# Sums of squares for the GDN key and query norms: matmul layout, added transpose step, and order of the key transposes

A Trainium2 kernel in raw Bass, reviewed for correctness before it was run.

## The reference

~~~python
import math
import jax
import jax.numpy as jnp
from jax import lax
import numpy as np
D_MODEL = 1024
BATCH = 1
SEQ = 512
DEPTH = 1
FOX_HEADS = 4
FOX_HEAD_DIM = D_MODEL // 16
RET_HEADS = 4
RET_HEAD_DIM = D_MODEL // 16
GDN_HEADS = 4
GDN_HEAD_DIM = D_MODEL // 8
FOX_WIDTH = FOX_HEADS * FOX_HEAD_DIM
RET_WIDTH = RET_HEADS * RET_HEAD_DIM
GDN_WIDTH = GDN_HEADS * GDN_HEAD_DIM
D_MIX = FOX_WIDTH + RET_WIDTH + GDN_WIDTH
Q_BLOCK = 128
RET_CHUNK = 128
GDN_CHUNK = 64
CONV_WIDTH = 4
RET_ANGLE_BASE = 10000.0
N_GROUPS = 4
EXPERTS_PER_GROUP = 8
TOP_K_EXPERTS = 2
EXPERT_FF = D_MODEL // 4
NORM_EPS = 1e-6
IN_SPLITS = (FOX_WIDTH, FOX_WIDTH, FOX_WIDTH, FOX_HEADS,
             RET_WIDTH, RET_WIDTH, RET_WIDTH, RET_WIDTH,
             GDN_WIDTH, GDN_WIDTH, GDN_WIDTH, GDN_WIDTH, GDN_HEADS, GDN_HEADS)
D_IN = sum(IN_SPLITS)
kernel_name = "hybrid_fox_retnet_gdn_hmoe"
F32 = jnp.float32
def rms_norm(x, w):
    xf = x.astype(F32)
    y = xf * lax.rsqrt(jnp.mean(xf * xf, axis=-1, keepdims=True) + NORM_EPS)
    return (y * w.astype(F32)).astype(x.dtype)
def head_rms(t):
    return t * lax.rsqrt(jnp.mean(t * t, axis=-1, keepdims=True) + NORM_EPS)
def l2_normalize(t):
    return t * lax.rsqrt(jnp.sum(t * t, axis=-1, keepdims=True) + NORM_EPS)
def split_columns(y):
    cuts = np.cumsum(IN_SPLITS)[:-1].tolist()
    return jnp.split(y, cuts, axis=-1)
def to_heads(t, n_heads):
    b, s, _ = t.shape
    return t.reshape(b, s, n_heads, -1).transpose(0, 2, 1, 3)
def merge_heads(t):
    b, h, s, d = t.shape
    return t.transpose(0, 2, 1, 3).reshape(b, s, h * d)
def rotary(t, pos):
    d = t.shape[-1]
    inv = 1.0 / (RET_ANGLE_BASE ** jnp.linspace(0.0, 1.0, d // 2, dtype=F32))
    ang = pos[:, None] * inv[None, :]
    cos, sin = jnp.cos(ang), jnp.sin(ang)
    t1, t2 = t[..., : d // 2], t[..., d // 2:]
    return jnp.concatenate([t1 * cos - t2 * sin, t1 * sin + t2 * cos], axis=-1)
def fox_attention(q, k, v, log_f):
    b, h, s, d = q.shape
    scale = d ** -0.5
    c = jnp.cumsum(log_f, axis=-1)
    nb = s // Q_BLOCK
    qb = q.reshape(b, h, nb, Q_BLOCK, d).transpose(2, 0, 1, 3, 4)
    cb = c.reshape(b, h, nb, Q_BLOCK).transpose(2, 0, 1, 3)
    kpos = jnp.arange(s)
    def one_block(args):
        q_blk, c_blk, i = args
        logits = jnp.einsum("bhqd,bhkd->bhqk", q_blk, k) * scale + c_blk[..., None] - c[..., None, :]
        qpos = i * Q_BLOCK + jnp.arange(Q_BLOCK)
        logits = jnp.where(kpos[None, :] <= qpos[:, None], logits, -jnp.inf)
        p = jax.nn.softmax(logits, axis=-1)
        return jnp.einsum("bhqk,bhkd->bhqd", p, v)
    o = lax.map(one_block, (qb, cb, jnp.arange(nb)))
    return o.transpose(1, 2, 0, 3, 4).reshape(b, h, s, d)
def retention(q, k, v):
    b, h, s, dk = q.shape
    dv = v.shape[-1]
    C = RET_CHUNK
    n = s // C
    log_g = jnp.log1p(-jnp.exp2(-5.0 - jnp.arange(h, dtype=F32)))
    idx = jnp.arange(C, dtype=F32)
    rel = idx[:, None] - idx[None, :]
    dmat = jnp.where(rel[None] >= 0, jnp.exp(jnp.maximum(rel, 0.0)[None] * log_g[:, None, None]), 0.0)
    qc = q.reshape(b, h, n, C, dk)
    kc = k.reshape(b, h, n, C, dk)
    vc = v.reshape(b, h, n, C, dv)
    scores = jnp.einsum("bhnid,bhnjd->bhnij", qc, kc) * dmat[None, :, None]
    o_intra = jnp.einsum("bhnij,bhnjv->bhniv", scores, vc)
    k_w = kc * jnp.exp((C - 1 - idx)[None, :] * log_g[:, None])[None, :, None, :, None]
    chunk_kv = jnp.einsum("bhncd,bhncv->nbhdv", k_w, vc)
    chunk_decay = jnp.exp(C * log_g)[None, :, None, None]
    def step(state, kv):
        return state * chunk_decay + kv, state
    _, s_prev = lax.scan(step, jnp.zeros((b, h, dk, dv), F32), chunk_kv)
    q_w = qc * jnp.exp((idx + 1.0)[None, :] * log_g[:, None])[None, :, None, :, None]
    o_inter = jnp.einsum("bhncd,nbhdv->bhncv", q_w, s_prev)
    return (o_intra + o_inter).reshape(b, h, s, dv)
def causal_depthwise_conv(x, w):
    kw, ch = w.shape
    return lax.conv_general_dilated(
        x, w[:, None, :].astype(x.dtype), window_strides=(1,), padding=[(kw - 1, 0)],
        dimension_numbers=("NWC", "WIO", "NWC"), feature_group_count=ch)
def gated_delta_rule(q, k, v, g, beta):
    b, h, s, dk = q.shape
    dv = v.shape[-1]
    C = GDN_CHUNK
    n = s // C
    qc = (q * dk ** -0.5).reshape(b, h, n, C, dk)
    kc = k.reshape(b, h, n, C, dk)
    vc = v.reshape(b, h, n, C, dv)
    gc = jnp.cumsum(g.reshape(b, h, n, C), axis=-1)
    bc = beta.reshape(b, h, n, C, 1)
    idx = jnp.arange(C)
    incl = idx[:, None] >= idx[None, :]
    strict = idx[:, None] > idx[None, :]
    diff = gc[..., :, None] - gc[..., None, :]
    decay = jnp.where(incl, jnp.exp(jnp.where(incl, diff, 0.0)), 0.0)
    kb = kc * bc
    lower = jnp.where(strict, jnp.einsum("bhnid,bhnjd->bhnij", kb, kc) * decay, 0.0)
    a_mat = lower + jnp.eye(C, dtype=F32)
    rhs = jnp.concatenate([vc * bc, kb * jnp.exp(gc)[..., None]], axis=-1)
    sol = lax.linalg.triangular_solve(a_mat, rhs, left_side=True, lower=True, unit_diagonal=True)
    u0, w = sol[..., :dv], sol[..., dv:]
    attn = jnp.where(incl, jnp.einsum("bhnid,bhnjd->bhnij", qc, kc) * decay, 0.0)
    g_last = gc[..., -1]
    q_g = qc * jnp.exp(gc)[..., None]
    k_tail = kc * jnp.exp(g_last[..., None] - gc)[..., None]
    xs = (jnp.moveaxis(u0, 2, 0), jnp.moveaxis(w, 2, 0), jnp.moveaxis(attn, 2, 0),
          jnp.moveaxis(q_g, 2, 0), jnp.moveaxis(k_tail, 2, 0), jnp.moveaxis(g_last, 2, 0))
    def step(state, inp):
        u0_i, w_i, attn_i, q_i, k_i, gl_i = inp
        u = u0_i - jnp.einsum("bhcd,bhdv->bhcv", w_i, state)
        o = jnp.einsum("bhcd,bhdv->bhcv", q_i, state) + jnp.einsum("bhij,bhjv->bhiv", attn_i, u)
        state = state * jnp.exp(gl_i)[..., None, None] + jnp.einsum("bhcd,bhcv->bhdv", k_i, u)
        return state, o
    _, o = lax.scan(step, jnp.zeros((b, h, dk, dv), F32), xs)
    return jnp.moveaxis(o, 0, 2).reshape(b, h, s, dv)
def hybrid_mixer(h, w_in, fox_forget_bias, gdn_conv_w, gdn_a_log, gdn_dt_bias, gdn_norm_w, w_out):
    b, s, _ = h.shape
    y = jnp.einsum("bsd,dn->bsn", h, w_in)
    fq, fk, fv, ff, rq, rk, rv, rg, gq, gk, gv, gz, ga, gb = split_columns(y)
    log_f = jax.nn.log_sigmoid(ff.astype(F32) + fox_forget_bias.astype(F32)).transpose(0, 2, 1)
    o_fox = fox_attention(to_heads(fq, FOX_HEADS).astype(F32), to_heads(fk, FOX_HEADS).astype(F32),
                          to_heads(fv, FOX_HEADS).astype(F32), log_f)
    o_fox = merge_heads(o_fox)
    pos = jnp.arange(s, dtype=F32)
    rq_h = rotary(to_heads(rq, RET_HEADS).astype(F32), pos)
    rk_h = rotary(to_heads(rk, RET_HEADS).astype(F32), pos) * RET_HEAD_DIM ** -0.5
    o_ret = retention(rq_h, rk_h, to_heads(rv, RET_HEADS).astype(F32))
    o_ret = merge_heads(head_rms(o_ret)) * jax.nn.silu(rg.astype(F32))
    qkv = jnp.concatenate([gq, gk, gv], axis=-1).astype(F32)
    qkv = jax.nn.silu(causal_depthwise_conv(qkv, gdn_conv_w.astype(F32)))
    cq, ck, cv = jnp.split(qkv, [GDN_WIDTH, 2 * GDN_WIDTH], axis=-1)
    log_a = -jnp.exp(gdn_a_log.astype(F32)) * jax.nn.softplus(ga.astype(F32) + gdn_dt_bias.astype(F32))
    beta = jax.nn.sigmoid(gb.astype(F32))
    o_gdn = gated_delta_rule(l2_normalize(to_heads(cq, GDN_HEADS)), l2_normalize(to_heads(ck, GDN_HEADS)),
                             to_heads(cv, GDN_HEADS), log_a.transpose(0, 2, 1), beta.transpose(0, 2, 1))
    o_gdn = merge_heads(head_rms(o_gdn) * gdn_norm_w.astype(F32)) * jax.nn.silu(gz.astype(F32))
    mix = jnp.concatenate([o_fox, o_ret, o_gdn], axis=-1).astype(h.dtype)
    return jnp.einsum("bsm,md->bsd", mix, w_out).astype(h.dtype)
def hier_moe(h, rg_w, rg_b, re_w, re_b, w1, w3, w2):
    b, s, d = h.shape
    t = h.reshape(b * s, d)
    n_exp = N_GROUPS * EXPERTS_PER_GROUP
    grp_prob = jax.nn.softmax(jnp.einsum("td,dg->tg", t, rg_w).astype(F32) + rg_b.astype(F32), axis=-1)
    grp_p, grp_idx = lax.top_k(grp_prob, 1)
    exp_logits = jnp.einsum("td,dn->tn", t, re_w).astype(F32).reshape(-1, N_GROUPS, EXPERTS_PER_GROUP)
    exp_logits = exp_logits + re_b.astype(F32)
    sel = jnp.take_along_axis(exp_logits, grp_idx[:, :, None], axis=1)[:, 0]
    exp_p, exp_idx = lax.top_k(jax.nn.softmax(sel, axis=-1), TOP_K_EXPERTS)
    gate_w = grp_p * exp_p / jnp.sum(exp_p, axis=-1, keepdims=True)
    flat = grp_idx * EXPERTS_PER_GROUP + exp_idx
    gates = jnp.einsum("tk,tkn->tn", gate_w, jax.nn.one_hot(flat, n_exp, dtype=F32))
    gates = gates.reshape(-1, N_GROUPS, EXPERTS_PER_GROUP)
    out = jnp.zeros((t.shape[0], d), F32)
    for gi in range(N_GROUPS):
        a = jnp.einsum("td,edf->tef", t, w1[gi]).astype(F32)
        u = jnp.einsum("td,edf->tef", t, w3[gi]).astype(F32)
        hid = jax.nn.silu(a) * u * gates[:, gi, :, None]
        out = out + jnp.einsum("tef,efd->td", hid, w2[gi].astype(F32))
    return out.reshape(b, s, d).astype(h.dtype)
def setup_inputs(seed: int = 0) -> dict:
    key = jax.random.key(seed)
    ks = jax.random.split(key, 20)
    def nrm(k, shape, scale):
        return scale * jax.random.normal(k, shape, F32)
    x = jax.random.normal(ks[0], (BATCH, SEQ, D_MODEL), F32)
    norm1_w = 1.0 + nrm(ks[1], (DEPTH, D_MODEL), 0.02)
    w_in = nrm(ks[2], (DEPTH, D_MODEL, D_IN), D_MODEL ** -0.5)
    fox_forget_bias = jnp.linspace(1.0, 5.0, FOX_HEADS, dtype=F32)[None, :] + nrm(ks[3], (DEPTH, FOX_HEADS), 0.1)
    gdn_conv_w = nrm(ks[4], (DEPTH, CONV_WIDTH, 3 * GDN_WIDTH), CONV_WIDTH ** -0.5)
    gdn_a_log = jnp.log(jax.random.uniform(ks[5], (DEPTH, GDN_HEADS), F32, 1.0, 16.0))
    dt = jnp.exp(jax.random.uniform(ks[6], (DEPTH, GDN_HEADS), F32, math.log(1e-3), math.log(0.1)))
    gdn_dt_bias = dt + jnp.log(-jnp.expm1(-dt))
    gdn_norm_w = 1.0 + nrm(ks[7], (DEPTH, GDN_HEAD_DIM), 0.02)
    w_out = nrm(ks[8], (DEPTH, D_MIX, D_MODEL), D_MIX ** -0.5)
    norm2_w = 1.0 + nrm(ks[9], (DEPTH, D_MODEL), 0.02)
    router_group_w = nrm(ks[10], (DEPTH, D_MODEL, N_GROUPS), D_MODEL ** -0.5)
    router_group_b = nrm(ks[11], (DEPTH, N_GROUPS), 0.01)
    router_expert_w = nrm(ks[12], (DEPTH, D_MODEL, N_GROUPS * EXPERTS_PER_GROUP), D_MODEL ** -0.5)
    router_expert_b = nrm(ks[13], (DEPTH, N_GROUPS, EXPERTS_PER_GROUP), 0.01)
    expert_w1 = nrm(ks[14], (DEPTH, N_GROUPS, EXPERTS_PER_GROUP, D_MODEL, EXPERT_FF), D_MODEL ** -0.5)
    expert_w3 = nrm(ks[15], (DEPTH, N_GROUPS, EXPERTS_PER_GROUP, D_MODEL, EXPERT_FF), D_MODEL ** -0.5)
    expert_w2 = nrm(ks[16], (DEPTH, N_GROUPS, EXPERTS_PER_GROUP, EXPERT_FF, D_MODEL), EXPERT_FF ** -0.5)
    final_norm_w = 1.0 + nrm(ks[17], (D_MODEL,), 0.02)
    return {"x": x, "norm1_w": norm1_w, "w_in": w_in, "fox_forget_bias": fox_forget_bias,
            "gdn_conv_w": gdn_conv_w, "gdn_a_log": gdn_a_log, "gdn_dt_bias": gdn_dt_bias,
            "gdn_norm_w": gdn_norm_w, "w_out": w_out, "norm2_w": norm2_w,
            "router_group_w": router_group_w, "router_group_b": router_group_b,
            "router_expert_w": router_expert_w, "router_expert_b": router_expert_b,
            "expert_w1": expert_w1, "expert_w3": expert_w3, "expert_w2": expert_w2,
            "final_norm_w": final_norm_w}
def reference(x, norm1_w, w_in, fox_forget_bias, gdn_conv_w, gdn_a_log, gdn_dt_bias, gdn_norm_w,
              w_out, norm2_w, router_group_w, router_group_b, router_expert_w, router_expert_b,
              expert_w1, expert_w3, expert_w2, final_norm_w):
    for l in range(DEPTH):
        h = rms_norm(x, norm1_w[l])
        x = x + hybrid_mixer(h, w_in[l], fox_forget_bias[l], gdn_conv_w[l], gdn_a_log[l],
                             gdn_dt_bias[l], gdn_norm_w[l], w_out[l])
        h = rms_norm(x, norm2_w[l])
        x = x + hier_moe(h, router_group_w[l], router_group_b[l], router_expert_w[l], router_expert_b[l],
                         expert_w1[l], expert_w3[l], expert_w2[l])
    return rms_norm(x, final_norm_w)
_drawn_inputs = setup_inputs
def setup_inputs(seed=0):
    import zlib
    import numpy as np
    out = dict(_drawn_inputs(seed))
    spreads = {}
    factors = {'gdn_norm_w': 3.372,
     'router_group_b': 15.118,
     'router_expert_b': 13.492,
     'final_norm_w': 8.255,
     'norm2_w': 3.113}
    for name, (base, spread) in spreads.items():
        noise = np.random.default_rng([zlib.crc32(name.encode()), seed]).standard_normal(out[name].shape)
        drawn = base * np.exp(spread * noise) if base else spread * noise
        out[name] = jnp.asarray(drawn.astype(out[name].dtype))
    for name, factor in factors.items():
        out[name] = (out[name] * factor).astype(out[name].dtype)
    return out
~~~

## The kernel before

This version passed the check below.

Parts that the change does not touch are left out, as marked.

~~~python
from contextlib import ExitStack
import math
import numpy as np
import concourse.bass as bass
from concourse import mybir
F32 = mybir.dt.float32
F32R = mybir.dt.float32r
BF16 = mybir.dt.bfloat16
I32 = mybir.dt.int32
U32 = mybir.dt.uint32
ACT = mybir.ActivationFunctionType
ALU = mybir.AluOpType
AX_X = mybir.AxisListType.X
P = 128
D = 1024
S = 512
T = S // P
KC = D // P
HK = KC // 2
NH = 4
HD = 64
GW = NH * P
EPS = 1e-6
NG = 4
EG = 8
NE = NG * EG
FF = 256
CAP = 64
PAIRS = NE // 2
NEG = -1e30
LEVELS = 6
HB = P // 2
FQ, FK, FV, FFG = 0, 256, 512, 768
RQ, RK, RV, RG = 772, 1028, 1284, 1540
GQ, GK, GV, GZ, GA, GB = 1796, 2308, 2820, 3332, 3844, 3848
WMAX = 260
GROUPS = [("n", "zb", GZ + 260, 260), ("n", "fv", FV, 260),
          ("t", "v0", GV, 256), ("t", "v1", GV + 256, 256), ("t", "k0", GK, 256), ("t", "k1", GK + 256, 256),
          ("t", "q0", GQ, 256), ("t", "q1", GQ + 256, 256),
          ("n", "rq", RQ, 256), ("n", "rk", RK, 256), ("n", "rv", RV, 256), ("n", "za", GZ, 260), ("n", "rg", RG, 256),
          ("t", "fq", FQ, 256), ("t", "fk", FK, 256)]
GIDX = {g[1]: i for i, g in enumerate(GROUPS)}
NIN = len(GROUPS)
NOUT = 4
GR_IN = 2 * NIN
GR = GR_IN + 2 * NOUT
AFTER = {g: [] for g in range(GR_IN)}
for _i in range(NIN):
    AFTER[2 * _i + 1].append(("evac", _i))
AFTER[3].append(("gates",))
AFTER[5].append(("gcum",))
AFTER[6] += [("vt", 0), ("vt", 1)]
AFTER[7].append(("cB",))
AFTER[8] += [("vt", 2), ("vt", 3)]
AFTER[9].append(("sq", 0, 0))
AFTER[11].append(("sq", 0, 1))
AFTER[12].append(("ss", 0))
AFTER[13].append(("sq", 1, 0))
AFTER[15].append(("sq", 1, 1))
AFTER[16] += [("ss", 1), ("kt",)]
AFTER[17] += [("prep", 0), ("prep", 1)]
AFTER[18].append(("xt", 0))
for _i in range(LEVELS):
    AFTER[18 + _i].append(("lv", 0, _i))
AFTER[24] += [("fin", 0), ("prep", 2), ("prep", 3)]
AFTER[25].append(("xt", 1))
for _i in range(LEVELS - 1):
    AFTER[25 + _i].append(("lv", 1, _i))
AFTER[26].append(("silu",))
AFTER[29] += [("lv", 1, LEVELS - 1), ("fin", 1)]
FOX = [(u // T, u % T) for u in range(NH * T)]
KSTEPS = len(FOX) + 2
WS = {3 * n: n for n in range(1, T)}
OO = {3 * n + 1: n for n in range(T)}
RS = {2: (0, 0), 3: (0, 2), 8: (2, 0), 9: (2, 2)}
RO = {4: 0, 5: 1, 10: 2, 11: 3}
MT = [0, 1, 4, 5, 6, 7, 2, 3]
PW = [S - j * P for j in range(T)]
POFF = [sum(PW[:j]) for j in range(T)]
def tensor_orders():
    a, b = [("par",)] + [("xT", t, i) for t in range(T) for i in range(2)], []
    for g in range(GR_IN):
        if g % 2 == 0:
            kind = GROUPS[g // 2][0]
            a += [("y", g // 2, n) for n in range(T if kind == "n" else 2)]
        for task in AFTER[g]:
            if task[0] == "vt":
                b.append(task)
            elif task[0] == "gcum":
                b.append(task)
            elif task[0] == "cB":
                b += [("cB", h) for h in range(NH)]
            elif task[0] == "ss":
                b.append(task)
            elif task[0] == "kt":
                b += [("kt", h) for h in range(NH)]
            elif task[0] == "prep":
                b += [(n, task[1]) for n in ("gcB", "bB", "KK", "QK")]
            elif task[0] == "xt":
                b += [("XT", 2 * task[1]), ("XT", 2 * task[1] + 1)]
            elif task[0] == "lv":
                _, pr, lv = task
                b += [("Y", 2 * pr, lv), ("Y", 2 * pr + 1, lv)]
                if lv:
                    b += [("UT", 2 * pr, lv), ("UT", 2 * pr + 1, lv)]
                b += [("Xp" if lv < LEVELS - 1 else "Up", 2 * pr + i, lv) for i in range(2)]
            elif task[0] == "fin":
                for t in (2 * task[1], 2 * task[1] + 1):
                    b += [("wT", t), ("u0", t)]
    b += [("rT", i) for i in range(4)]
    for k in range(KSTEPS):
        if k < 16:
            a.append(("fS", k))
        if 1 <= k <= 16:
            a.append(("fT", k - 1))
        if k >= 2:
            a.append(("fO", k - 2))
        if k in WS:
            b.append(("wS", WS[k]))
        if k in OO:
            b.append(("o", OO[k]))
            if OO[k] < T - 1:
                b.append(("Sp", OO[k]))
        if k in RS:
            n, j0 = RS[k]
            b += [("rS", n + i, j) for j in (j0, j0 + 1) for i in range(2)]
        if k in RO:
            b.append(("rO", RO[k]))
    a += [("mT", c) for c in MT]
    for n in range(NOUT):
# ... lines 131 to 133 left out
ORDER_A, ORDER_B = tensor_orders()
BANK = {}
# ... lines 136 to 146 left out
CONST = {}
_at = 0
for _name, _n in [("ident", P), ("eps", 1), ("eps128", 1), ("ones", P), ("iota", CAP), ("tok1", T), ("thr", 8),
                  ("desc", NE), ("gdesc", NG), ("rankm", P), ("tri", P), ("strict", P), ("negmask", P), ("nM1", HB), ("id64", HB),
                  ("cos", T * 32), ("sin", T * 32), ("nM", (LEVELS - 1) * HB), ("dm", NH * S)]:
    CONST[_name] = (_at, _n)
    _at += _n
NCONST = _at
NSTAY = CONST["tri"][0]
def constant_table():
# ... lines 157 to 163 left out
    put("rankm", row < col)
    put("ident", row == col)
    put("strict", row < col)
    put("ones", np.ones((P, P)))
    bits = np.concatenate([np.where(col > row, NEG, 0.0), row == col], 1).astype(np.float32).view(np.uint32) >> 16
    put("negmask", bits.astype(np.uint16).view(np.float32))
# ... lines 170 to 173 left out
    for n in range(LEVELS - 1):
        b = 2 << n
        lv.append(-((row // (2 * b) == blk // (2 * b)) & (row % (2 * b) >= b) & (blk % (2 * b) < b)).astype(np.float32))
    put("nM", np.stack(lv, 1))
    dm = []
    for h in range(NH):
        rel = np.arange(S)[None, :] - row
        dm.append(np.where(rel >= 0, np.exp(np.maximum(rel, 0) * math.log1p(-(2.0 ** (-5 - h)))), 0.0) * HD ** -0.5)
    put("dm", np.stack(dm, 1))
    lin = (np.arange(HD // 2, dtype=np.float32) / np.float32(HD // 2 - 1)).astype(np.float32)
# ... lines 184 to 188 left out
    put("iota", np.tile(np.arange(CAP), (P, 1)))
    put("tok1", pos + 1)
    put("thr", np.tile(np.arange(8) * CAP, (P, 1)))
    put("desc", np.tile(NE - np.arange(NE), (P, 1)))
    put("gdesc", np.tile(NG - np.arange(NG), (P, 1)))
# ... lines 194 to 196 left out
def build(nc, consts, x, n1w, w_in, foxb, convw, alog, dtb, gnw, w_out, n2w, rgw, rgb, rew, reb,
          ew1, ew3, ew2, fnw, out):
    KB = 1024
    BASE = 16512
# ... lines 201 to 203 left out
    RM = R2 + 29 * KB
# ... lines 205 to 207 left out
    R5 = R9 + 20 * KB
    R4 = R5 + 8 * KB
    R3 = R4 + 20 * KB
    with ExitStack() as ctx:
        def at(name, shape, offset, dt=F32):
            return nc.alloc_sbuf_tensor_at(name, shape, dt, offset=BASE + offset)
        def sem(name):
            return ctx.enter_context(nc.semaphore(name))
        arena = ctx.enter_context(nc.sbuf_tensor("arena", [P, (229344 - BASE) // 4 - 16], F32))
        CT = at("CT", [P, NCONST], C0)
        def const(name, *dims):
            a, n = CONST[name]
            v = CT[:, a:a + n]
            return v if not dims else v.rearrange(dims[0], **dims[1])
        tri, ident, strict = const("tri"), const("ident"), const("strict")
        maskb = const("negmask").bitcast(BF16)
        ones, eps = const("ones"), const("eps")
        nM = const("nM", "p (l n) -> p l n", dict(l=LEVELS - 1))
        id64 = const("id64")
# ... lines 227 to 231 left out
        PDT = at("PDT", [P, 4], q0 + 32)
        PAL = at("PAL", [P, 4], q0 + 64)
        PFB = at("PFB", [P, 4], q0 + 96)
        PRB = at("PRB", [P, NG + NE], q0 + 128)
        PCW = at("PCW", [P, 4, 12], q0 + 288)
        PGN = at("PGN", [P, P], q0 + 480)
# ... lines 238 to 241 left out
        raw = [at(f"raw{i}", [P, HK, WMAX], R2 + i * gsz) for i in range(3)]
        whi = [at(f"whi{i}", [P, HK, WMAX], R2 + (3 + i) * gsz, F32R) for i in range(2)]
        wlo = [at(f"wlo{i}", [P, HK, WMAX], R2 + (5 + i) * gsz, F32R) for i in range(2)]
        assert 7 * gsz <= 29 * KB
        X0 = at("X0", [P, T, D], RM)
        mix = at("mix", [P, T, D], RM)
        rq = at("rq", [P, T, 256], R7)
        rk = at("rk", [P, T, 256], R7 + 4 * KB)
        rv = at("rv", [P, T, 256], R7 + 8 * KB)
        oret = at("oret", [P, T, 256], R7)
        osq = at("osq", [P, T, 256], R7 + 4 * KB)
        fqT = at("fqT", [P, 2, S], R8)
        fkT = at("fkT", [P, 2, S], R8 + 4 * KB)
        fv = at("fv", [P, T, 256], R8 + 8 * KB)
        cB8 = at("cB8", [P, NH, S], R9)
        n1b = at("n1b", [P, D], R9 + 12 * KB)
        PW48 = at("PW48", [4 * 12, P], R9)
        rqs = at("rqs", [P, 16], q0 - 64)
        junk = at("junk", [P, D], R9 + 8 * KB)
        cacc = [at(f"cacc{i}", [P, S], R9 + (8 + 2 * i) * KB) for i in range(2)]
        vS = [at(f"vS{i}", [P, S], R9 + (12 + 2 * i) * KB) for i in range(2)]
        nrm = [at(f"nrm{i}", [P, S], R4 + 2 * i * KB) for i in range(4)]
        rtmp = [at(f"rtmp{i}", [P, T, NH, 32], R9 + (8 + 2 * i) * KB) for i in range(4)]
        Sx = [at(f"Sx{i}", [P, S], R9 + (8 + 2 * i) * KB) for i in range(2)]
        Pf = [at(f"Pf{i}", [P, S], R9 + (12 + 2 * i) * KB) for i in range(2)]
        PT = [at(f"PT{i}", [P, T, P], R9 + (16 + 2 * i) * KB) for i in range(2)]
        small = at("small", [P, 1024], R9 + 16 * KB)
        attnT = at("attnT", [P, T, NH, P], R5)
        def pair(name, slot):
            return [at(f"{name}{i}", [P, NH, P], R4 + (slot * 2 + i) * 2 * KB) for i in range(2)]
        Nm, Xm, Um, Ym, Dm = (pair(n, i) for i, n in enumerate(("Nm", "Xm", "Um", "Ym", "Dm")))
        def compact(a, n):
            return a.rearrange("p h n -> p (h n)")[:, n * NH * HB:(n + 1) * NH * HB].rearrange("p (h n) -> p h n", h=NH)
        Xc, Uc, Yc = [compact(a, 0) for a in Xm], [compact(a, 1) for a in Xm], [compact(a, 0) for a in Ym]
        UP, DN = slice(0, HB), slice(HB, P)
        rqT = at("rqT", [P, 2, S], R4)
        rkT = at("rkT", [P, 2, S], R4 + 4 * KB)
        retP = [at("retP0", [P, sum(PW)], R4 + 8 * KB), at("retP1", [P, sum(PW)], R1)]
        St = at("St", [P, NH, P], R4 + 18 * KB)
        qT = at("qT", [P, NH, S], R3)
        kT = at("kT", [P, NH, S], R3 + 8 * KB)
        vb = at("vb", [P, T, NH, P], R3 + 16 * KB)
        kbg = at("kbg", [P, T, NH, P], R3 + 24 * KB)
# ... lines 285 to 295 left out
        GAB = sml(0, 32).rearrange("p (t n) -> p t n", t=T)
        FFT = sml(32, 16).rearrange("p (t n) -> p t n", t=T)
# ... lines 298 to 303 left out
        lf, lfc = sml(496, 16), sml(608, 16)
        ssk, ssq, rks, br, bgr, etr = (sml(512 + 16 * i, 16) for i in range(6))
        pb = [ctx.enter_context(nc.psum_tensor(f"bank{i}", [P, 512], F32)) for i in range(8)]
        full = [sem(f"full{i}") for i in range(8)]
# ... lines 308 to 341 left out
        CONVN = {"v0": 0, "v1": 2, "k0": 4, "k1": 6, "q0": 8, "q1": 10}
# ... lines 343 to 372 left out
        TG = at("TG", [P, T, PAIRS, 4], R3 + 38 * KB)
# ... lines 374 to 380 left out
        zt = at("zt", [P, D], R3 + 32 * KB)
        rv4 = lambda a, n, w: (rtA if n == 0 else rtB)[:, a:a + T * w].rearrange("p (t n) -> p t n", t=T)
        Wt, rank, oh1, oh2, LG = rv4(0, 0, NE), rv4(128, 0, NE), rv4(256, 0, NE), rv4(384, 0, NE), rv4(512, 0, NG + NE)
        r1 = lambda i: rtA[:, 656 + 4 * i:660 + 4 * i]
        gm, gmx, gsum, gp, m1, m2, mm1, e2, den, gate0, gate1, ss2, r2, ssf, rf = (r1(i) for i in range(15))
        ssp = rtA[:, 740:756]
# ... lines 387 to 393 left out
        h2d = nc.dram_tensor("h2d", [S, D], F32, kind="Internal")
        yd = nc.dram_tensor("yd", [2 * S, D], F32, kind="Internal")
# ... lines 396 to 414 left out
        LAST = [(0, 1), (2, 3), (4, 7), (5, 6)]
# ... lines 416 to 436 left out
        def _(sp):
# ... lines 438 to 513 left out
            with sp.Fori(0, n) as p:
                for u in range(PAIRS - 3):
                    U = p * PAIRS + u
# ... lines 517 to 544 left out
        def _(pe):
# ... lines 546 to 554 left out
            def granule(g):
# ... lines 556 to 560 left out
                for b in range(T if kind == "n" else 2):
# ... lines 562 to 566 left out
                    for c in range(HK):
# ... lines 568 to 578 left out
                        for i, (l, r) in enumerate(terms):
                            m = pe.matmul(o, l, r, start=(kc == 0 and i == 0), stop=(kc == KC - 1 and i == 2),
                                          skip_group_check=True)
                    if half == 1:
                        end(m, name)
                if half == 0:
                    m.then_inc(half_used, 1)
            def four(name, f):
                ps = begin(name)
                for h in range(NH):
# ... lines 589 to 591 left out
            def blocks(name, f, parts=(UP, DN)):
# ... lines 593 to 596 left out
                end(m, name)
            def mm(o, l, r):
                return pe.matmul(o, l, r, start=True, stop=True)
            def task(k):
                if k[0] == "vt":
                    h = k[1]
                    pe.wait_ge(silu_done, h + 1)
                    four(k, lambda t, o: pe.transpose(o, vS[h % 2][:, t * P:(t + 1) * P], ident))
                elif k[0] == "gcum":
                    pe.wait_ge(gates_done, 1)
                    ps = begin(k)
                    mm(ps[:, 0:16], tri, gg)
                    mm(ps[:, 16:32], ones, gg)
                    pe.matmul(ps[:, 32:48], tri, lf, start=True, stop=False)
                    end(pe.matmul(ps[:, 32:48], ones, lfc, start=False, stop=True), k)
                elif k[0] == "cB":
                    pe.wait_ge(cum_done, 2)
                    for h in range(NH):
                        four(("cB", h), lambda t, o: mm(o, c8[:, 4 * t + h:4 * t + h + 1].broadcast_to([P, P]), ident))
                elif k[0] == "ss":
                    ps = begin(k)
                    for h in range(NH):
                        pe.wait_ge(sq_done, NH * k[1] + h + 1)
                        for t in range(T):
                            m = mm(ps[:, 4 * t + h:4 * t + h + 1], nrm[h][:, t * P:(t + 1) * P], ones[:, 0:1])
                    end(m, k)
                elif k[0] == "kt":
                    for h in range(NH):
                        four(("kt", h), lambda t, o: pe.transpose(o, kT[:, h, t * P:(t + 1) * P], ident))
                elif k[0] == "prep":
                    t = k[1]
                    tk = slice(t * P, (t + 1) * P)
                    pe.wait_ge(rk_done, 1)
                    four(("gcB", t), lambda h, o: mm(o, cum[:, 4 * t + h:4 * t + h + 1].broadcast_to([P, P]), ident))
                    four(("bB", t), lambda h, o: mm(o, br[:, 4 * t + h:4 * t + h + 1].broadcast_to([P, P]), ident))
                    four(("KK", t), lambda h, o: mm(o, kT[:, h, tk], kT[:, h, tk]))
                    four(("QK", t), lambda h, o: mm(o, kT[:, h, tk], qT[:, h, tk]))
                elif k[0] == "xt":
                    for t in (2 * k[1], 2 * k[1] + 1):
                        pe.wait_ge(uinit, t + 1)
                        blocks(("XT", t), lambda h, r, o: mm(o, Uc[t % 2][r, h, :], id64[r, :]))
                elif k[0] == "lv":
                    _, pr, lv = k
                    for i in range(2):
                        t = 2 * pr + i
                        wait_read(pe, ("Xp", t, lv - 1) if lv else ("XT", t))
                        if lv < LEVELS - 1:
                            blocks(("Y", t, lv), lambda h, r, o: mm(o, Nm[i][r, h, r], Xc[i][r, h, :]))
                        else:
                            blocks(("Y", t, lv), lambda h, r, o: mm(o, Nm[i][UP, h, DN], Xc[i][UP, h, :]), (DN,))
                    if lv:
                        for i in range(2):
                            blocks(("UT", 2 * pr + i, lv), lambda h, r, o: mm(o, Xc[i][r, h, :], id64[r, :]))
                    for i in range(2):
                        t = 2 * pr + i
# ... lines 652 to 654 left out
                        if lv < LEVELS - 1:
                            blocks(("Xp", t, lv), lambda h, r, o: mm(o, Uc[i][r, h, :], Yc[i][r, h, :]))
                        else:
                            blocks(("Up", t, lv), lambda h, r, o: mm(o, Yc[i][DN, h, :], Um[i][DN, h, DN]), (UP,))
                elif k[0] == "fin":
                    for i in range(2):
                        t = 2 * k[1] + i
                        wait_read(pe, ("Up", t, LEVELS - 1))
                        pe.wait_ge(kt_done, NH)
                        four(("wT", t), lambda h, o: mm(o, kbg[:, t, h, :], Um[i][:, h, :]))
                        four(("u0", t), lambda h, o: mm(o, Um[i][:, h, :], vb[:, t, h, :]))
            pe.wait_ge(s_const, 16)
            pe.wait_ge(s_cw, 16)
            name = ("par",)
            end(pe.transpose(begin(name)[:, 0:48], PW48[:, :], ident[0:48, 0:48]), name)
            for t in range(T):
                pe.wait_ge(xn_done, t + 1)
                for i in range(2):
                    four(("xT", t, i), lambda c, o: pe.transpose(o, X0[:, t, (4 * i + c) * P:(4 * i + c + 1) * P], ident))
            for g in range(GR_IN):
                granule(g)
                for k in AFTER[g]:
                    task(k)
            for i in range(4):
                src = rq if i < 2 else rk
                pe.wait_ge(rot_done, 1 if i < 2 else 2)
                four(("rT", i), lambda t, o: pe.transpose(o, src[:, t, (i % 2) * P:(i % 2 + 1) * P], ident))
            pe.wait_ge(y_copied, 6)
            for k in range(KSTEPS):
# ... lines 684 to 691 left out
                if 1 <= k <= 16:
# ... lines 693 to 696 left out
                    for j in range(t + 1):
                        m = pe.transpose(ps[:, j * P:(j + 1) * P], Pf[(k - 1) % 2][:, j * P:(j + 1) * P], ident)
                    end(m, name)
                if k >= 2:
# ... lines 701 to 708 left out
                if k in WS:
                    n = WS[k]
                    wait_read(pe, ("Sp", n - 1))
                    four(("wS", n), lambda h, o: mm(o, kbg[:, n, h, :], St[:, h, :]))
                if k in OO:
                    n = OO[k]
# ... lines 715 to 724 left out
                    if n < T - 1:
                        four(("Sp", n), lambda h, o: mm(o, ktail[:, n, h, :], vb[:, n, h, :]))
                if k in RS:
                    n, j0 = RS[k]
                    for i in range(4):
                        wait_read(pe, ("rT", i))
                    for j in (j0, j0 + 1):
                        pair_banks = [begin(("rS", n + i, j)) for i in range(2)]
                        for i in range(2):
                            hp = slice(i * HD, (i + 1) * HD)
                            end(mm(pair_banks[i][:, 0:PW[j]], rkT[hp, n // 2, j * P:(j + 1) * P], rqT[hp, n // 2, j * P:S]),
                                ("rS", n + i, j))
                if k in RO:
# ... lines 738 to 748 left out
            for c in MT:
# ... lines 750 to 754 left out
                elif c >= 4:
                    pe.wait_ge(mixg_done, c - 3)
                four(("mT", c), lambda t, o: pe.transpose(o, mix[:, t, c * P:(c + 1) * P], ident))
            for c in MT[-4:]:
                wait_read(pe, ("mT", c))
            def turn_x2(n):
                for c in (2 * n, 2 * n + 1):
                    for t in range(T):
                        wait_read(pe, ("y", NIN + n, t))
                    four(("hT", c), lambda t, o: pe.transpose(o, x2[:, t, c * P:(c + 1) * P], ident))
            def logits(n):
                ps = begin(("lg",)) if n == 0 else psum(("lg",))
                if n == 0:
                    pe.wait_ge(rw_ready, 1)
                for c in (2 * n, 2 * n + 1):
                    b, used = BANK[("hT", c)]
                    pe.wait_ge(free[b], used + 1)
                    for t in range(T):
                        m = pe.matmul(ps[:, t * (NG + NE):(t + 1) * (NG + NE)], x2T[:, c, t * P:(t + 1) * P],
                                      rw[:, c, :], start=(c == 0 and t == 0), stop=(c == KC - 1),
                                      skip_group_check=True)
                if n == NOUT - 1:
# ... lines 777 to 814 left out
            def turn(U, s, use):
                pe.wait_ge(gathered[s], use * 16 + 16)
                pe.wait_ge(xt_ready, 2 * U + 2)
                for c in range(KC):
                    m = pe.transpose(pb[1 + c // 4][:, (c % 4) * P:(c % 4 + 1) * P], xg[s][:, c * P:(c + 1) * P], ident)
                m.then_inc(xt_full, 1)
            def start(p):
# ... lines 822 to 824 left out
            def unit(p, u):
# ... lines 826 to 837 left out
                if u == PAIRS - 1:
                    pe.wait_ge(idx_ready, U + 2)
                    for t in range(T):
                        m = pe.transpose(pb[0][:, t * P:(t + 1) * P], sel[:, t, :, :].rearrange("p a n -> p (a n)"), ident)
                    m.then_inc(selt_full, 1)
                pe.wait_ge(w3_full[s], third(p, u) * 16 + 16)
# ... lines 844 to 854 left out
                for c in range(2):
                    m = pe.transpose(pb[4][:, c * P:(c + 1) * P], hid[:, c, :], ident)
                m.then_inc(ht_full, 1)
                if u + 3 < PAIRS:
# ... lines 859 to 889 left out
        def _(act):
# ... lines 891 to 914 left out
            def evac(n):
                kind, what, _, w = GROUPS[n]
                if kind == "n":
                    for t in range(T):
                        name = ("y", n, t)
                        wait_full(act, name)
                        ps = psum(name)
                        cp = lambda dst, src: act.activation(dst, src, ACT.Copy)
                        if what == "fv":
                            cp(fv[:, t, :], ps[:, 0:256])
# ... lines 925 to 966 left out
                            weight_high(act, 2 * n + 4)
            def task(k):
                if k[0] == "evac":
                    evac(k[1])
                elif k[0] == "gates":
                    act.wait_ge(gexp_in, 1)
                    act.activation(e8, az, ACT.Exp, scale=-1.0)
                    act.activation(eb.rearrange("p (t n) -> p t n", t=T), GAB[:, :, 4:8], ACT.Exp, scale=-1.0)
                    act.activation(ea, PAL[:, :], ACT.Exp).then_inc(gexp_done, 1)
                elif k[0] == "gcum":
                    act.wait_ge(cum_done, 3)
                    act.activation(egc, cum[:, 0:16], ACT.Exp)
                    act.activation(egl, cum[:, 16:32], ACT.Exp)
                    act.activation(etl, tl, ACT.Exp).then_inc(cexp_done, 1)
                elif k[0] == "cB":
                    for h in range(NH):
                        name = ("cB", h)
                        wait_full(act, name)
                        release(act.activation(cB8[:, h, :], psum(name)[:, :], ACT.Copy), name)
                    act.wait_ge(free[BANK[name][0]], BANK[name][1] + 1)
                    act.sem_inc(cB_done, 1)
                elif k[0] == "ss" and k[1] == 1:
                    act.wait_ge(ss_read, 2)
                    act.activation(rks, ssk, ACT.Sqrt, bias=eps)
                    act.activation(rqs[:, :], ssq, ACT.Sqrt, scale=float(P), bias=const("eps128")).then_inc(root_done, 1)
                elif k[0] == "prep":
                    t = k[1]
                    i = t % 2
                    act.wait_ge(d_raw, t + 1)
                    name = ("gcB", t)
                    if t >= 2:
                        wait_read(act, ("Up", t - 2, LEVELS - 1))
                    j = act.activation(Xm[i][:, :, :], psum(name)[:, :].rearrange("p (h n) -> p h n", h=NH), ACT.Exp)
                    release(j, name)
                    act.activation(Dm[i][:, :, :], Dm[i][:, :, :], ACT.Exp).then_inc(d_exp, 1)
                elif k[0] == "xt":
                    for t in (2 * k[1], 2 * k[1] + 1):
                        name = ("XT", t)
                        wait_full(act, name)
                        release(act.activation(Xc[t % 2], vb4(name), ACT.Copy), name)
                elif k[0] == "silu":
                    act.wait_ge(z_in, 3)
                    act.activation(mix[:, :, 256:D], mix[:, :, 256:D], ACT.Silu).then_inc(silu2_done, 1)
                    act.activation(PDT[0:1, 0:1], eps[0:1, :], ACT.Exp)
                elif k[0] == "lv" and k[2]:
                    for i in range(2):
                        name = ("UT", 2 * k[1] + i, k[2])
# ... lines 1014 to 1026 left out
            for g in range(GR_IN):
                plain = g % 2 and GROUPS[g // 2][1] not in CONVN
                if not plain and (g % 2 or g < 2 or GROUPS[g // 2 - 1][1] not in CONVN):
                    weight_high(act, g + 2)
                for k in AFTER[g]:
                    task(k)
                    if plain and k[0] == "evac":
                        weight_high(act, g + 2)
            for i in range(4):
# ... lines 1036 to 1088 left out
            for j in range(2 * NOUT):
                if j + 2 < 2 * NOUT:
                    weight_high(act, GR_IN + j + 2)
                if j and j % 2 == 0:
                    squares_and_columns(j // 2 - 1)
            squares_and_columns(NOUT - 1)
# ... lines 1095 to 1107 left out
            def unit(p, u):
# ... lines 1109 to 1116 left out
                if u + 1 < PAIRS:
                    turned(U + 1)
            passes(act, unit, lambda p: turned(p * PAIRS))
            act.activation(PDT[0:1, 0:1], eps[0:1, :], ACT.Sqrt)
            for t in range(T):
# ... lines 1122 to 1126 left out
        def _(pool):
# ... lines 1128 to 1140 left out
            weight_low(1)
            def task(k):
                if k[0] == "prep":
                    t = k[1]
# ... lines 1145 to 1169 left out
            for g in range(GR_IN):
                weight_low(g + 2)
                for k in AFTER[g]:
                    task(k)
            pool.wait_ge(silu2_done, 1)
            for t in range(T):
# ... lines 1176 to 1226 left out
        def _(dve):
# ... lines 1228 to 1272 left out
            def gates():
# ... lines 1274 to 1294 left out
                dve.reciprocal(beta, eb)
                t3 = lambda a: a.rearrange("p (t n) -> p t n", t=T)
                link(dve.tensor_tensor(t3(gg), sp8[:, :, 0:4], ea.unsqueeze(1).broadcast_to([P, T, 4]), ALU.mult))
                dve.tensor_scalar(t3(lf), sp8[:, :, 4:8], -1.0, None, ALU.mult)
# ... lines 1299 to 1303 left out
            def task(k):
                if k[0] == "evac":
                    evac(k[1])
                elif k[0] == "sq":
                    for h in (2 * k[2], 2 * k[2] + 1):
                        dve.wait_ge(silu_done, NH * (k[1] + 1) + h + 1)
                        src = (kT if k[1] == 0 else qT)[:, h, :]
                        dve.tensor_tensor(nrm[h][:, :], src, src, ALU.mult).then_inc(sq_done, 1)
                elif k[0] == "gates":
                    gates()
                elif k[0] == "gcum":
                    wait_full(dve, k)
                    dve.tensor_copy(cum, psum(k)[:, 0:48]).then_inc(cum_done, 1)
                    dve.wait_ge(cum_done, 1)
                    dve.tensor_scalar(c8, cum[:, 32:48], -float(HD ** 0.5), None, ALU.mult).then_inc(cum_done, 1)
                    release(dve.tensor_tensor(tl, cum[:, 16:32], cum[:, 0:16], ALU.subtract), k)
                    dve.wait_ge(free[BANK[k][0]], BANK[k][1] + 1)
                    dve.sem_inc(cum_done, 1)
                    dve.wait_ge(cexp_done, 1)
                    link(dve.tensor_tensor(bgc, beta, egc, ALU.mult))
                elif k[0] == "vt":
                    h = k[1]
                    wait_full(dve, k)
                    dve.wait_ge(gates_done, 1)
                    bv = beta.rearrange("p (t n) -> p t n", t=T)[:, :, h:h + 1].broadcast_to([P, T, P])
                    release(dve.tensor_tensor(vb[:, :, h, :], v4(k), bv, ALU.mult), k)
                    dve.wait_ge(free[BANK[k][0]], BANK[k][1] + 1)
                    dve.sem_inc(vb_done, 1)
                elif k[0] == "ss":
                    wait_full(dve, k)
                    release(dve.tensor_copy(ssk if k[1] == 0 else ssq, psum(k)[:, 0:16]), k)
                    dve.wait_ge(free[BANK[k][0]], BANK[k][1] + 1)
                    dve.sem_inc(ss_read, 1)
                    if k[1]:
                        dve.wait_ge(root_done, 1)
                        link(dve.reciprocal(rks, rks))
                        dve.reciprocal(rqs[:, :], rqs[:, :])
                        dve.tensor_tensor(br, beta, rks, ALU.mult)
                        dve.tensor_tensor(bgr, bgc, rks, ALU.mult)
                        link(dve.tensor_tensor(etr, etl, rks, ALU.mult))
                        dve.sem_inc(rk_done, 1)
                elif k[0] == "kt":
                    dve.wait_ge(s_zero, 16 * 2 * T)
                    for h in range(NH):
                        name = ("kt", h)
                        wait_full(dve, name)
                        f = lambda a: a.rearrange("p (t n) -> p t n", t=T)[:, :, h:h + 1].broadcast_to([P, T, P])
                        dve.tensor_tensor(kbg[:, :, h, :], v4(name), f(bgr), ALU.mult)
                        release(dve.tensor_tensor(ktail[:, :, h, :], v4(name), f(etr), ALU.mult), name)
                        dve.wait_ge(free[BANK[name][0]], BANK[name][1] + 1)
                        dve.sem_inc(kt_done, 1)
                elif k[0] == "prep":
# ... lines 1356 to 1383 left out
                    dve.wait_ge(qg_ready, t + 1)
                    half = lambda m, r: m[r, :].unsqueeze(1).broadcast_to([HB, NH, HB])
                    dve.tensor_tensor(Yc[i][UP, :, :], Nm[i][UP, :, UP], half(const("nM1"), UP), ALU.mult)
                    link(dve.tensor_tensor(Yc[i][DN, :, :], Nm[i][DN, :, DN], half(const("nM1"), DN), ALU.mult))
# ... lines 1388 to 1406 left out
            for g in range(GR_IN):
                for k in AFTER[g]:
                    task(k)
            for k in range(KSTEPS):
                if k < 16:
# ... lines 1412 to 1426 left out
                if k in WS:
# ... lines 1428 to 1431 left out
                    release(dve.tensor_tensor(vb[:, n, :, :], v4(name), vb[:, n, :, :], ALU.add), name)
                if k in OO and OO[k] < T - 1:
                    n = OO[k]
                    name = ("Sp", n)
# ... lines 1436 to 1445 left out
                if k in RS:
                    n0, j0 = RS[k]
                    for jj in (j0, j0 + 1):
                        for n in (n0, n0 + 1):
                            name = ("rS", n, jj)
                            wait_full(dve, name)
                            if n >= 2 and jj == 0:
                                wait_full(dve, ("rO", n - 2))
                            release(dve.tensor_tensor(retP[n % 2][:, POFF[jj]:POFF[jj] + PW[jj]], psum(name)[:, 0:PW[jj]],
# ... lines 1455 to 1491 left out
            dve.tensor_copy(rankb[:, :], const("rankm"))
            dve.tensor_copy(onesb[:, :], ones)
            dve.wait_ge(s_x2, 16 * T)
            for n in range(NOUT):
# ... lines 1496 to 1516 left out
            def top(src, desc, mx_, one, scratch, n):
                b = lambda a: a.unsqueeze(2).broadcast_to([P, T, n])
                link(dve.tensor_reduce(mx_, src, AX_X, ALU.max))
                link(dve.tensor_tensor(scratch, src, b(mx_), ALU.is_equal))
# ... lines 1521 to 1591 left out
            def unit(p, u):
# ... lines 1593 to 1595 left out
                dve.wait_ge(ht_full, U + 1)
                v = lambda a: a.rearrange("q (p c) -> q p c", c=2)
                dve.scalar_tensor_tensor(out=hid[:, :, :].rearrange("q c p -> q p c"), in0=v(pb[7][:, 0:FF]),
                                         scalar=slot[:, u, 1:2], in1=v(sa[:, :]), op0=ALU.mult,
# ... lines 1600 to 1616 left out
            def start(p):
                for k in range(3):
                    one_hots(p * PAIRS + k, k)
                    if isinstance(p, int) and k == 0:
                        choice_weights()
                    entries(p * PAIRS + k, k, k, p * PAIRS)
                    if isinstance(p, int) and k == 0:
                        gate_columns()
                        dve.wait_ge(gw_full, 1)
# ... lines 1626 to 1652 left out
_INS = ["x", "norm1_w", "w_in", "fox_forget_bias", "gdn_conv_w", "gdn_a_log", "gdn_dt_bias", "gdn_norm_w", "w_out",
        "norm2_w", "router_group_w", "router_group_b", "router_expert_w", "router_expert_b",
        "expert_w1", "expert_w3", "expert_w2", "final_norm_w"]
_OUTS = [((1, S, D), "float32")]
def kernel(**inputs):
# ... lines 1658 to 1664 left out
    args = [nc.dram_tensor("const_dram", table.shape, _mybir.dt.from_np(table.dtype), kind="ExternalInput").ap()]
    for name in _INS:
# ... lines 1667 to 1671 left out
        args.append(nc.dram_tensor(f"in_{name}_dram", a.shape, _mybir.dt.from_np(a.dtype), kind="ExternalInput").ap())
    for i, (shape, dtype) in enumerate(_OUTS):
        dt = _mybir.dt.from_np(_np.dtype(dtype))
        args.append(nc.dram_tensor(f"out_{i}_dram", shape, dt, kind="ExternalOutput").ap())
# ... lines 1676 to 1679 left out
~~~

## The change

The per-token sums of squares of k and q came from sixteen one-column matmuls per operand, each with a fresh 128-column stationary load. The new code keeps a 32-column block of ones stationary and streams each head's 512 squares through it, so head h fills PSUM partitions 32h to 32h+31 with its row of sums. VectorE copies that bank to the SBUF buffer `sst`, TensorE transposes it in four blocks, and one column per head is picked into `ssk` or `ssq` in the old `4*t + h` order. Two of the four key transposes move ahead of the second transpose step, so TensorE has work while VectorE copies.

~~~diff
--- before.py
+++ after.py
@@ -54,11 +54,11 @@
 AFTER[8] += [("vt", 2), ("vt", 3)]
 AFTER[9].append(("sq", 0, 0))
 AFTER[11].append(("sq", 0, 1))
 AFTER[12].append(("ss", 0))
-AFTER[13].append(("sq", 1, 0))
+AFTER[13] += [("ssT", 0), ("sq", 1, 0)]
 AFTER[15].append(("sq", 1, 1))
-AFTER[16] += [("ss", 1), ("kt",)]
+AFTER[16] += [("ss", 1), ("kt2",), ("ssT", 1), ("kt",)]
 AFTER[17] += [("prep", 0), ("prep", 1)]
 AFTER[18].append(("xt", 0))
 for _i in range(LEVELS):
     AFTER[18 + _i].append(("lv", 0, _i))
@@ -89,12 +89,12 @@
             elif task[0] == "gcum":
                 b.append(task)
             elif task[0] == "cB":
                 b += [("cB", h) for h in range(NH)]
-            elif task[0] == "ss":
+            elif task[0] in ("ss", "ssT"):
                 b.append(task)
-            elif task[0] == "kt":
-                b += [("kt", h) for h in range(NH)]
+            elif task[0] in ("kt", "kt2"):
+                b += [("kt", h) for h in ((0, 1) if task[0] == "kt2" else (2, 3))]
             elif task[0] == "prep":
                 b += [(n, task[1]) for n in ("gcB", "bB", "KK", "QK")]
             elif task[0] == "xt":
                 b += [("XT", 2 * task[1]), ("XT", 2 * task[1] + 1)]
@@ -259,8 +259,9 @@
         rqs = at("rqs", [P, 16], q0 - 64)
         junk = at("junk", [P, D], R9 + 8 * KB)
         cacc = [at(f"cacc{i}", [P, S], R9 + (8 + 2 * i) * KB) for i in range(2)]
         vS = [at(f"vS{i}", [P, S], R9 + (12 + 2 * i) * KB) for i in range(2)]
+        sst = at("sst", [P, S], R4 + 12 * KB)
         nrm = [at(f"nrm{i}", [P, S], R4 + 2 * i * KB) for i in range(4)]
         rtmp = [at(f"rtmp{i}", [P, T, NH, 32], R9 + (8 + 2 * i) * KB) for i in range(4)]
         Sx = [at(f"Sx{i}", [P, S], R9 + (8 + 2 * i) * KB) for i in range(2)]
         Pf = [at(f"Pf{i}", [P, S], R9 + (12 + 2 * i) * KB) for i in range(2)]
@@ -616,13 +617,15 @@
                 elif k[0] == "ss":
                     ps = begin(k)
                     for h in range(NH):
                         pe.wait_ge(sq_done, NH * k[1] + h + 1)
-                        for t in range(T):
-                            m = mm(ps[:, 4 * t + h:4 * t + h + 1], nrm[h][:, t * P:(t + 1) * P], ones[:, 0:1])
+                        m = mm(ps[32 * h:32 * h + 32, :], ones[:, 0:32], nrm[h][:, :])
                     end(m, k)
-                elif k[0] == "kt":
-                    for h in range(NH):
+                elif k[0] == "ssT":
+                    wait_read(pe, ("ss", k[1]))
+                    four(k, lambda t, o: pe.transpose(o, sst[:, t * P:(t + 1) * P], ident))
+                elif k[0] in ("kt", "kt2"):
+                    for h in ((0, 1) if k[0] == "kt2" else (2, 3)):
                         four(("kt", h), lambda t, o: pe.transpose(o, kT[:, h, t * P:(t + 1) * P], ident))
                 elif k[0] == "prep":
                     t = k[1]
                     tk = slice(t * P, (t + 1) * P)
@@ -984,9 +987,9 @@
                         wait_full(act, name)
                         release(act.activation(cB8[:, h, :], psum(name)[:, :], ACT.Copy), name)
                     act.wait_ge(free[BANK[name][0]], BANK[name][1] + 1)
                     act.sem_inc(cB_done, 1)
-                elif k[0] == "ss" and k[1] == 1:
+                elif k[0] == "ssT" and k[1] == 1:
                     act.wait_ge(ss_read, 2)
                     act.activation(rks, ssk, ACT.Sqrt, bias=eps)
                     act.activation(rqs[:, :], ssq, ACT.Sqrt, scale=float(P), bias=const("eps128")).then_inc(root_done, 1)
                 elif k[0] == "prep":
@@ -1330,9 +1333,15 @@
                     dve.wait_ge(free[BANK[k][0]], BANK[k][1] + 1)
                     dve.sem_inc(vb_done, 1)
                 elif k[0] == "ss":
                     wait_full(dve, k)
-                    release(dve.tensor_copy(ssk if k[1] == 0 else ssq, psum(k)[:, 0:16]), k)
+                    if k[1]:
+                        wait_read(dve, ("ssT", 0))
+                    release(dve.tensor_copy(sst[:, :], psum(k)[:, :]), k)
+                elif k[0] == "ssT":
+                    wait_full(dve, k)
+                    cols = psum(k)[:, :].rearrange("p (t h n) -> p t h n", h=NH, n=32)[:, :, :, 0]
+                    release(dve.tensor_copy((ssk if k[1] == 0 else ssq).rearrange("p (t h) -> p t h", t=T), cols), k)
                     dve.wait_ge(free[BANK[k][0]], BANK[k][1] + 1)
                     dve.sem_inc(ss_read, 1)
                     if k[1]:
                         dve.wait_ge(root_done, 1)
~~~

## The check

The check is the build for the chip, then a run in the instruction-level simulator with its race detector on. The run must end, and the outputs must be finite and agree with the reference within bounds. The ways it can end:

A. it passes
B. a data race: two accesses to the same memory (SBUF, PSUM or DRAM) that nothing orders, a PSUM bank conflict among them
C. a semaphore race: a wait that different increments can meet, or an increment or clear that is not ordered with a wait and can change what the wait sees
D. deadlock or hang: instructions wait on each other for ever, whether the build finds the cycle, the simulator stops, or the run times out
E. NaN or inf turns up in an output or on the way
F. wrong values: finite, but they differ from the reference by more than the check allows
G. a read of memory that was never written or still holds another tile's data, or an access out of bounds
H. the build refuses the kernel: no space, an operand or instruction that the hardware rules do not allow, or a check of the builder such as low-precision accumulation
I. the chip stops the program with an error

## The review, before the run

**Layout of the sums.** `mm(ps[32 * h:32 * h + 32, :], ones[:, 0:32], nrm[h][:, :])` has K=128, M=32, N=512 and fills one bank exactly. The four outputs start at partitions 0, 32, 64 and 96, so all 128 partitions are written before the copy.

Each matmul has start and stop set. The Trainium skill's PSUM page gives the cleared region as the bank times the quadrants written, so head h+1 does not disturb head h.

After the transpose, block t holds `sst[32h+n, 128t+p]` at partition p, column 128t+32h+n. The `"p (t h n) -> p t h n"` view with n=0 therefore yields (t, h), and the destination `"p (t h) -> p t h"` is column 4t+h, as before. All data is fp32, and the VectorE read takes its single input from PSUM.

**Start partition 96.** No visible earlier matmul writes there; `blocks` uses 0 and 64. The skill's TensorE page lists 0/32/64/96 as legal column tiles. The builder's own derivation of the tile position is not shown. This place deserves the least trust.

**`sst`.** It occupies R4+12 to R4+14 KB, which is `Ym[0]`. `nrm` ends at R4+8 KB, so the two do not overlap.
- Write 0 to read 0: `wait_read(pe, ("ss", k[1]))` waits for the release on the VectorE copy.
- Read 0 to write 1: VectorE has already passed `wait_full` for `("ssT", 0)`. The added `wait_read(dve, ("ssT", 0))` is redundant but harmless.
- Read 1 to reuse as `Ym[0]`: the visible writer is prep on VectorE, after it waited for `("ssT", 1)`. TensorE's prep waits on `rk_done`, raised later still, and the other engines' prep follows from it.
- Earlier tenants: nothing visible uses R4 above 8 KB before prep. Some address lines are hidden.

**`nrm` reuse.** `("sq", 1, 0)` overwrites `nrm[0..1]` after VectorE's `wait_full` on `("ss", 0)`. That wait is still there, one granule earlier.

**Bank order.** `tensor_orders` and TensorE's task loop both walk `AFTER`. Around granule 16 both give ss1, kt0, kt1, ssT1, kt2, kt3. Bank numbers and use counts are regenerated from that order, so a shift of two entries carries through `BANK`. The later fixed `pb[...]` uses follow the logits, which need every `hT` bank read.

**Deadlock around the split.** VectorE has no `kt2` branch. It reads ss1, then ssT1, and only then kt0 to kt3. TensorE must therefore reach ssT1 with kt0 and kt1 unread.
- With four banks in rotation, ssT1 takes ssT0's bank, already read; kt2 takes ss1's bank and kt3 takes kt0's.
- With three banks, ssT1 takes ss1's bank, also read.
- Only two banks would lock, since ssT1 would want kt0's bank. Group A keeps four accumulators open for an "n" group, so four banks for B is the natural split, but that code is hidden.

At granule 13 TensorE waits for VectorE's `("ss", 0)` copy, which precedes `evac` 6 in VectorE's order, so there is no cycle.

**Counts.** `ss_read` rises once per `ssT`, two in all; ScalarE waits for 2 in its `ssT` 1 branch. `root_done`, `rk_done` and `kt_done` are unchanged. `sq_done` thresholds are still `NH * k[1] + h + 1`. The `ss` branch no longer raises `ss_read`, so ScalarE cannot start early.

**Fall-through.** ScalarE has no visible branch for `kt2` or `("ssT", 0)`, and VectorE none for `kt2`. Its visible conditions test `k[0]` first, so the shorter tuples do not index out of range.

**Key transposes.** `kT` readiness still comes through `sq_done`, waited on in the preceding `ss` task.

**Numerics.** These are the same fp32 sums, passed through one identity transpose like the others in the kernel. No new cancellation arises.

Chances: A 0.63, B 0.05, C 0.02, D 0.05, E 0.01, F 0.03, G 0.02, H 0.17, I 0.02

Forecast: A

## The result

The version passed the check. It also gave the right result on a Trainium2 chip.

## An earlier try

An earlier version of this change read memory that it had not written, or went out of bounds:

~~~text
RuntimeError: Attempt to read data for sbuf tensor small_99 (id: 57) accessed memory that's uninitialized
~~~

From that version to this one:

~~~diff
--- before.py
+++ after.py
@@ -51,19 +51,19 @@
 AFTER[5].append(("gcum",))
 AFTER[6] += [("vt", 0), ("vt", 1)]
 AFTER[7].append(("cB",))
 AFTER[8] += [("vt", 2), ("vt", 3)]
 AFTER[9].append(("sq", 0, 0))
 AFTER[11].append(("sq", 0, 1))
 AFTER[12].append(("ss", 0))
 AFTER[13] += [("ssT", 0), ("sq", 1, 0)]
 AFTER[15].append(("sq", 1, 1))
-AFTER[16] += [("ss", 1), ("kt",), ("ssT", 1)]
+AFTER[16] += [("ss", 1), ("kt2",), ("ssT", 1), ("kt",)]
 AFTER[17] += [("prep", 0), ("prep", 1)]
 AFTER[18].append(("xt", 0))
 for _i in range(LEVELS):
     AFTER[18 + _i].append(("lv", 0, _i))
 AFTER[24] += [("fin", 0), ("prep", 2), ("prep", 3)]
 AFTER[25].append(("xt", 1))
 for _i in range(LEVELS - 1):
     AFTER[25 + _i].append(("lv", 1, _i))
 AFTER[26].append(("silu",))
@@ -86,20 +86,20 @@
         for task in AFTER[g]:
             if task[0] == "vt":
                 b.append(task)
             elif task[0] == "gcum":
                 b.append(task)
             elif task[0] == "cB":
                 b += [("cB", h) for h in range(NH)]
             elif task[0] in ("ss", "ssT"):
                 b.append(task)
-            elif task[0] == "kt":
-                b += [("kt", h) for h in range(NH)]
+            elif task[0] in ("kt", "kt2"):
+                b += [("kt", h) for h in ((0, 1) if task[0] == "kt2" else (2, 3))]
             elif task[0] == "prep":
                 b += [(n, task[1]) for n in ("gcB", "bB", "KK", "QK")]
             elif task[0] == "xt":
                 b += [("XT", 2 * task[1]), ("XT", 2 * task[1] + 1)]
             elif task[0] == "lv":
                 _, pr, lv = task
                 b += [("Y", 2 * pr, lv), ("Y", 2 * pr + 1, lv)]
                 if lv:
                     b += [("UT", 2 * pr, lv), ("UT", 2 * pr + 1, lv)]
@@ -254,19 +254,19 @@
         fkT = at("fkT", [P, 2, S], R8 + 4 * KB)
         fv = at("fv", [P, T, 256], R8 + 8 * KB)
         cB8 = at("cB8", [P, NH, S], R9)
         n1b = at("n1b", [P, D], R9 + 12 * KB)
         PW48 = at("PW48", [4 * 12, P], R9)
         rqs = at("rqs", [P, 16], q0 - 64)
         junk = at("junk", [P, D], R9 + 8 * KB)
         cacc = [at(f"cacc{i}", [P, S], R9 + (8 + 2 * i) * KB) for i in range(2)]
         vS = [at(f"vS{i}", [P, S], R9 + (12 + 2 * i) * KB) for i in range(2)]
-        sst = at("sst", [P, S], R4 + 8 * KB)
+        sst = at("sst", [P, S], R4 + 12 * KB)
         nrm = [at(f"nrm{i}", [P, S], R4 + 2 * i * KB) for i in range(4)]
         rtmp = [at(f"rtmp{i}", [P, T, NH, 32], R9 + (8 + 2 * i) * KB) for i in range(4)]
         Sx = [at(f"Sx{i}", [P, S], R9 + (8 + 2 * i) * KB) for i in range(2)]
         Pf = [at(f"Pf{i}", [P, S], R9 + (12 + 2 * i) * KB) for i in range(2)]
         PT = [at(f"PT{i}", [P, T, P], R9 + (16 + 2 * i) * KB) for i in range(2)]
         small = at("small", [P, 1024], R9 + 16 * KB)
         attnT = at("attnT", [P, T, NH, P], R5)
         def pair(name, slot):
             return [at(f"{name}{i}", [P, NH, P], R4 + (slot * 2 + i) * 2 * KB) for i in range(2)]
@@ -617,20 +617,20 @@
                 elif k[0] == "ss":
                     ps = begin(k)
                     for h in range(NH):
                         pe.wait_ge(sq_done, NH * k[1] + h + 1)
                         m = mm(ps[32 * h:32 * h + 32, :], ones[:, 0:32], nrm[h][:, :])
                     end(m, k)
                 elif k[0] == "ssT":
                     wait_read(pe, ("ss", k[1]))
                     four(k, lambda t, o: pe.transpose(o, sst[:, t * P:(t + 1) * P], ident))
-                elif k[0] == "kt":
-                    for h in range(NH):
+                elif k[0] in ("kt", "kt2"):
+                    for h in ((0, 1) if k[0] == "kt2" else (2, 3)):
                         four(("kt", h), lambda t, o: pe.transpose(o, kT[:, h, t * P:(t + 1) * P], ident))
                 elif k[0] == "prep":
                     t = k[1]
                     tk = slice(t * P, (t + 1) * P)
                     pe.wait_ge(rk_done, 1)
                     four(("gcB", t), lambda h, o: mm(o, cum[:, 4 * t + h:4 * t + h + 1].broadcast_to([P, P]), ident))
                     four(("bB", t), lambda h, o: mm(o, br[:, 4 * t + h:4 * t + h + 1].broadcast_to([P, P]), ident))
                     four(("KK", t), lambda h, o: mm(o, kT[:, h, tk], kT[:, h, tk]))
                     four(("QK", t), lambda h, o: mm(o, kT[:, h, tk], qT[:, h, tk]))
~~~

## Which parts matter

Each of these was run through the same check:

- the change without its part at lines 620 to 624 (from `for t in range(T):`) of the kernel before: was refused by the build ("AssertionError: ('ss', 1) /   line 545, in build: @block.tensor /   line 678, in _: task(k)")
- the change without its part at lines 1334 to 1334 (from `release(dve.tensor_copy(ssk if k[1] == 0 else ssq, psum(k)[:, 0:16]), `) of the kernel before: deadlocked ("DeadlockException: Deadlock detected! / simulate(): machine quiescent with 58 timeline(s) still parked — deadlock: /   core 0 I-1198: parked on DeviceAcquire { device: Engine { engine: PE, component: WAIT_STAGE }, role: OTHER, parts: DeviceParts { mask: 65535, mode: 0 } }")

## Why

**VectorE must finish `ssT` 1 before `kt`.** In VectorE's `kt` branch, `dve.tensor_tensor(kbg[:, :, h, :], v4(name), f(bgr), ALU.mult)` reads `bgr`, and the next line reads `etr`. Both are computed at the end of what is now the `ssT` branch, under `if k[1]:`. Before the change that tail belonged to `ss` 1, which stood before `kt`.

The earlier try had `AFTER[16] += [("ss", 1), ("kt",), ("ssT", 1)]`. VectorE then reached `kt` with `bgr` and `etr` unwritten, and the run stopped with an uninitialized read of `small_99`. The definition of `sml` is left out, so placing `bgr` and `etr` in `small` is an inference from the names and the order.

The passing version uses `[("ss", 1), ("kt2",), ("ssT", 1), ("kt",)]`. TensorE's transposes need only `kT` and `ident`, so two of them may go ahead. VectorE has no `kt2` branch, so it evacuates all four heads under `kt`, after `ssT` 1. A `kt2` branch there multiplying by `bgr` would bring the early read back (not run).

**Unequal orders on two engines.** TensorE issues ss1, kt0, kt1, ssT1, kt2, kt3; VectorE reads ss1, ssT1, kt0 to kt3. At ssT1 TensorE needs a bank while kt0 and kt1 are unread, and `wait_read(pe, ("ss", k[1]))` needs only VectorE's copy, which VectorE makes first. The run ended, so the bank rotation leaves room. The number of banks is left out.

**Release of each new bank use.** `ssT` takes an entry of its own in `ORDER_B` and must be released. Without the VectorE part, VectorE keeps the old `ss` branch and never releases `ssT`. TensorE issues `("ssT", 0)` in granule 13 and later needs that bank, or its count, again. That run deadlocked with a PE instruction parked. Which wait stalled first is not shown.

**Order table against issue order.** Without the TensorE part, `ssT` stays in `ORDER_B` but is never issued, and the build stops with `AssertionError: ('ss', 1)`. That fits a check that each name issued is the next in the list. The assertion itself is left out.

**`sst`.** VectorE writes it, TensorE reads it after `wait_read` on `("ss", k[1])`, and VectorE writes it again only after `wait_full` on `("ssT", 0)`. Its bytes at R4+12 KB are `Ym[0]`, which is next written in prep, after `ssT` 1 is full. The race detector found nothing.

**Values.** Head h fills partitions 32h to 32h+31, and the transposed view at n=0 gives column 4t+h. A wrong stride would have mixed heads or tokens. The check and the chip both agree with the reference.

**Not settled.** The last edit also moved `sst` from R4+8 KB, which is `Um[0]`, to R4+12 KB. Neither edit was run alone, so whether the old place would have failed is open. The run without the VectorE part reports no uninitialized read of `sst`, although no printed line would have written it there. Why is not shown; a hidden line may have written those bytes earlier.

## On a chip

The result states that this version also gave the right result on a Trainium2 chip, so the simulator pass is backed by a hardware run. The point that rested most on hardware is four start-flag matmuls sharing one bank in separate quadrants; the PSUM page of the Trainium skill supports it with measurements of the cleared region. Repeated runs on the chip are not shown.

## The review in hindsight

The forecast was right. The step that bears most on the outcome was the trace of unequal orders: "VectorE has no `kt2` branch. It reads ss1, then ssT1, and only then kt0 to kt3."

The review used that order only to look for a deadlock over banks. It never said that VectorE's `kt` branch reads `bgr` and `etr`, which the `ssT` 1 branch writes. That is the dependency that best explains the earlier try's failure, and the printed `kt` and `ss` branches show it. The review therefore gave G 0.02 without closing the most sensitive read in the change.

The place it trusted least, the output at start partition 96, was accepted by the build and by the chip. Its claim that the added `wait_read(dve, ("ssT", 0))` is redundant was not run.

## What to carry to other kernels

When a step is split in two and its tail moves to the later half, list every value that tail produces and find each reader on every engine. The earlier try stopped on an uninitialized read once a consumer stood before the moved tail. When one engine is allowed to run ahead, let only the work that needs none of those values move, and check that the consuming engine's order stays behind the producer, that a wait and not program order alone separates the write from the read, and that the banks left unread still leave one for the next step. Each new bank use issued through `begin` also needs its entry in the issue order, and its release if a later step needs that bank, or its count, again: with TensorE's issue left out the build refused the kernel, and with VectorE's read and release left out the run deadlocked.
